# A change to a kernel

A Trainium2 kernel in raw Bass. Each change is traced through the code before it is run; then its result is given, and at the end why.

## The inputs

From the reference program:

~~~python
D_MODEL = 1024
BATCH = 1
SEQ = 256
DEPTH = 4
N_MIXERS = 3
EPS = 1e-6
SB_HEAD_DIM = 64
SB_HEADS = D_MODEL // SB_HEAD_DIM
Q_BLOCK = 128
CHUNK = 128
SG_WIDTH = D_MODEL
SG_GROUPS = 8
SG_HEAD_DIM = SG_WIDTH // SG_GROUPS
SSM_GROUP = 16
SSM_GROUPS = D_MODEL // SSM_GROUP
SSM_STATE = 64
DT_MIN = 1e-3
DT_MAX = 1e-1
D_FF = 2816
CONV_K = 3
N_A = (DEPTH + 2) // 3
N_B = (DEPTH + 1) // 3
N_C = DEPTH // 3
DEPTH_2 = 1
GRID_W = 64
CTX_LEN = 256
ROPE_THETA = 10000.0
V_HEAD_DIM = 128
QK_NOPE_DIM = 128
QK_ROPE_DIM = 64
Q_LORA_RANK = 256
KV_LORA_RANK = 256
MLA_HEADS = D_MODEL // (2 * V_HEAD_DIM)
MLA_WIDTH = MLA_HEADS * V_HEAD_DIM
QK_HEAD_DIM = QK_NOPE_DIM + QK_ROPE_DIM
HGRN_KEY_DIM = 128
HGRN_VAL_DIM = 128
HGRN_HEADS = D_MODEL // (2 * HGRN_VAL_DIM)
HGRN_WIDTH = HGRN_HEADS * HGRN_KEY_DIM
CHUNK_2 = 64
MIX_WIDTH = MLA_WIDTH + HGRN_HEADS * HGRN_VAL_DIM
IN_COLS = sum(IN_SIZES)
D_FF_2 = -(-8 * D_MODEL // (3 * 256)) * 256
_drawn_inputs = setup_inputs
def setup_inputs(seed=0):
    out = dict(first_inputs(seed))
    for name, value in second_inputs(seed + 1).items():
        if name != "x":
            out[name + "_2"] = value
    return out
def setup_inputs(seed=0):
    import zlib
    import numpy as np
    out = dict(_drawn_inputs(seed))
    spreads = {}
    factors = {'sg_norm_g': 2.915,
     'ssm_lam_re': 8.0,
     'ssm_log_dt': 2.725,
     'ssm_b_re': 3.581,
     'ssm_b_im': 3.573,
     'ssm_c_re': 3.613,
     'ssm_c_im': 3.474,
     'ffn_conv_b': 4.426,
     'ctx_2': 4.007,
     'g_norm_mix_2': 3.686,
     'g_norm_ffn_2': 3.736,
     'g_q_norm_2': 8.0,
     'w_uq_2': 2.977,
     'g_kv_norm_2': 8.0,
     'lb_fwd_2': 7.446,
     'lb_bwd_2': 8.0,
     'g_hgrn_norm_2': 8.0}
    for name, (base, spread) in spreads.items():
        noise = np.random.default_rng([zlib.crc32(name.encode()), seed]).standard_normal(out[name].shape)
        drawn = base * np.exp(spread * noise) if base else spread * noise
        out[name] = __import__('jax').numpy.asarray(drawn.astype(out[name].dtype))
    for name, factor in factors.items():
        out[name] = (out[name] * factor).astype(out[name].dtype)
    return out
~~~

## The kernel

This version passes the check below. Parts that the changes do not touch are left out, as marked.

~~~python
from contextlib import ExitStack
import numpy as np
import concourse.bass as bass
from concourse import mybir
F32 = mybir.dt.float32
R32 = mybir.dt.float32r
BF16 = mybir.dt.bfloat16
ALU = mybir.AluOpType
ACT = mybir.ActivationFunctionType
AX = mybir.AxisListType
P = 128
T = 256
D = 1024
KT = D // P
EPS = 1e-6
UNIT = 2048
RING = 3
FF = 2816
FT = FF // P
HEADS = 16
PLAN = [("qkv", 12), ("wo", 4), ("ffn", 33), ("sg", 8), ("wo", 4), ("ffn", 33), ("ssm", 4),
        ("mod", 8), ("glu", 8), ("ffn", 33), ("qkv", 12), ("wo", 4), ("ffn", 33),
        ("in2", 14), ("wo", 4), ("ffn", 33)]
STARTS = [sum(n for _, n in PLAN[:i]) for i in range(len(PLAN) + 1)]
UNITS = STARTS[-1]
MODS = (STARTS[7], 8),
ATT0, ATT1 = STARTS[0], STARTS[10]
LATE = tuple(range(8, 16)) + (16,) + tuple(range(8))
def split_index(u):
    return u - sum(min(max(u - m, 0), n) for m, n in MODS)
def unit_of(s):
    for m, n in MODS:
        if s >= m:
            s += n
    return s
def is_mod(u):
    return any(m <= u < m + n for m, n in MODS)
def parts(n, cut):
    return [(i, min(i + 2, n)) for i in range(0, n, 2)] if cut else [(0, n)]
def step5(s):
    return s % 2, s // 2
def quarters(d):
    first, second, whole = slice(0, CH // 2), slice(CH // 2, CH), slice(0, CH)
    return ((first, whole), (second, second)) if d == 0 else ((first, first), (second, whole))
def vector_columns():
    at, n = {}, 0
    for name, k in (("norm_g", 4 * 2 * KT), ("final_norm_g", KT), ("sg_norm_g", KT), ("ssm_d", KT),
                    ("conv", 4 * 2 * FT * 4), ("b_mod", 6 * KT), ("g_mix", KT), ("g_ffn", KT),
                    ("g_q", 2), ("g_kv", 2), ("lb_fwd", 8), ("lb_bwd", 8), ("g_on", 1),
                    ("g_final", KT), ("c", 2 * KT), ("eps", 1),
                    ("lam_re", 32), ("lam_im", 32), ("log_dt", 32)):
        at[name] = n
        n += k
    return at, n
VC, NVEC = vector_columns()
GAINS = VC["sg_norm_g"]
CI, CNU, CNO, CON, CMK, CTR, CRT, CTB, CRO = 0, 128, 256, 384, 512, 640, 768, 832, 896
NCST = 960
QHEADS = 4
NOPE, ROPE = 128, 64
CH = 64
IN0 = STARTS[13]
RAW_USED = (IN0 + 6, IN0 + 7)
ITEMS, OUT0 = IN0 + 8, IN0 + 14
class Tally:
    def __init__(self):
        self.u = 0
        self.s = 0
        self.pp = 0
        self.norm = 0
        self.op = 0
        self.up = 0
        self.hid = 0
        self.acc = 0
        self.att = 0
        self.xn = 0
        self.normed = 0
        self.wide = 0
        self.free = 0
        self.bank = 0
def program(nc, wst, mst, crow, vec, cst, xin, sgw, sgb, sbc, ctxin, ropes, out):
    with ExitStack() as ctx:
        def sb(name, shape, dt=F32):
            return ctx.enter_context(nc.sbuf_tensor(name, shape, dt))
        def sem(name):
            return ctx.enter_context(nc.semaphore(name))
        raw = sb("raw", [P, RING, UNIT])
        whi = sb("whi", [P, RING, UNIT], R32)
        wlo = sb("wlo", [P, RING, UNIT], R32)
        XH = sb("XH", [P, KT, 2 * T], R32)
        XL = sb("XL", [P, KT, 2 * T], R32)
        HH = sb("HH", [P, 2, T], R32)
        HL = sb("HL", [P, 2, T], R32)
        XT = sb("XT", [P, KT, T])
        AR = sb("AR", [P, 20480])
        VEC = sb("VEC", [P, NVEC])
        CST = sb("CST", [P, NCST])
        MKB = sb("MKB", [P, P], BF16)
        IDB = sb("IDB", [P, P], BF16)
        ZB = sb("ZB", [P, 512], BF16)
        MODV = sb("MODV", [P, 6 * KT, 2])
        MODG = sb("MODG", [P, 2, KT, 2])
        SM = sb("SM", [P, 512])
        PS = ctx.enter_context(nc.psum_tensor("PS", [P, 8, 512], F32))
        def ar(off, *shape):
            n = int(np.prod(shape))
            v = AR[:, off:off + n]
            if len(shape) == 2:
                return v.rearrange("p (a b) -> p a b", b=shape[1])
            if len(shape) == 3:
                return v.rearrange("p (a b c) -> p a b c", b=shape[1], c=shape[2])
            return v
        ident, negU, negones, ones = (CST[:, o:o + P] for o in (CI, CNU, CNO, CON))
        tril = CST[:, CTR:CTR + P]
        rt = CST[:, CRT:CRT + 64]
        def vcol(name, i):
            return VEC[:, VC[name] + i:VC[name] + i + 1]
        SCP = SM[:, 256:512].rearrange("p (k s) -> p k s", s=32)
        MROW = AR[:, 2048:2560]
        CROW = AR[:, 0:D]
        CSS, CRMS, CINV = (AR[:, 1840 + 2 * i:1842 + 2 * i] for i in range(3))
        ML = AR[:, 2048:4096], AR[:, 4096:6144]
        UA = ar(0, 2, 2, T)
        DG = AR[:, 1024:1280]
        SQ = ar(2048, KT, T)
        CA = ar(4096, 2, 2, T)
        SG = ar(5120, 2, T)
        HID = ar(5632, 2, T)
        RMS = SM[:, 0:T]
        RSTD = SM[:, T:2 * T]
        RSTX = AR[:, 1280:1536]
        B0 = 6144
        XN = ar(B0, KT, T)
        GG, GX = ar(1536, KT, 2), AR[:, 1552:1560]
        R1, I1, R11, R2, I2, I12 = (AR[:, 1560 + 2 * i:1562 + 2 * i] for i in range(6))
        DG1 = AR[:, 1576:1832]
        RMSC, RCOL = SM[:, 248:250], SM[:, 250:252]
        QK = ar(B0, 2 * KT, T)
        V = ar(B0 + 4096, 2, D)
        ZC = ar(B0 + 6144, 2, 768)
        EX = ar(B0 + 7680, 2, 768)
        LN = ar(B0 + 9216, 2, 768)
        SP = ar(B0 + 10752, 2, 768)
        WB = ar(B0 + 12288, 2, 768)
        GV = ar(B0, 2, D)
        GU = ar(B0 + 2048, KT, T)
        GS = ar(B0 + 4096, KT, T)
        GW = ar(B0 + 6144, 8, P)
        GB = ar(B0 + 7168, 8, P)
        GJ = ar(B0 + 8192, 2, D)
        TC = ar(B0 + 12288, 32, 64)
        TS = ar(B0 + 10240, 32, 64)
        MG = ar(B0 + 4096, 32, 64)
        U5 = ar(B0 + 6144, KT, T)
        CRE = ar(B0 + 8192, 32, 32)
        CIM = ar(B0 + 9216, 32, 32)
        BX = [[ar(B0 + 2048 * (1 - ph) + 1024 * ri, KT, P) for ri in range(2)] for ph in range(2)]
        C2RE, C2IM = ar(4096, 32, 32), ar(5120, 32, 32)
        C2D = [ar(B0 + 7168 + 512 * i, 32, 16) for i in range(2)]
        SBC = ar(B0 + 2048, 32, 64)
        PHT = ar(4096, 32, 64)
        PHN = ar(2048, 32, 64)
# ... lines 163 to 212 left out
        names = ["const_in", "vec_in", "x_in", "sg_in", "s5_in", "w_hi", "w_lo", "w_used", "pp_taken",
# ... lines 214 to 228 left out
        S = {n: sem(n) for n in names}
# ... lines 230 to 232 left out
        def _(sp):
# ... lines 234 to 241 left out
            def load(u0, j, it=None):
# ... lines 243 to 245 left out
                if is_mod(before):
                    sp.wait_ge(S["w_used"], before + 1 + step)
                else:
                    sp.wait_ge(S["w_lo"], split_index(before) + 1 + step)
                    if before in RAW_USED:
                        sp.wait_ge(S["w_used"], before + 1)
# ... lines 252 to 292 left out
        def _(act):
            t = Tally()
            def split_hi(s, it=None):
# ... lines 296 to 298 left out
                if s >= RING:
                    act.wait_ge(S["w_used"], unit_of(s - RING) + 1 + RING * step)
# ... lines 301 to 305 left out
            def used(u, step=0):
                act.wait_ge(S["w_used"], u + 1 + step)
# ... lines 308 to 325 left out
            def norm(shift=None, at=0):
                rms()
                for k in range(KT):
                    act.wait_ge(S["xn_ready"], t.xn + 1)
                    t.xn += 1
                    if shift is None:
                        act.activation(XH[:, k, at:at + T], XN[:, k, :], ACT.Copy).then_inc(S["op_hi"], 1)
                    else:
                        sh = MODV[:, shift[0] + k, shift[1]:shift[1] + 1]
                        act.activation(XH[:, k, at:at + T], XN[:, k, :], ACT.Identity, bias=sh)\
# ... lines 336 to 346 left out
            def scales():
                ahead(t.u)
                act.wait_ge(S["col_sum"], t.free + 1)
                act.activation(RMSC, PS[:, 6, 0:2], ACT.Sqrt, bias=vcol("eps", 0), scale=1.0 / D)\
                    .then_inc(S["rmsc_ready"], 1)
                t.free += 1
                if t.free == 8:
# ... lines 354 to 380 left out
            def ffn(layer, conv=True, aside=None, tail=None, then=None):
                u0, q0, up0, hid0 = t.u, t.pp, t.up, t.hid
                def up(j, it=None):
# ... lines 384 to 395 left out
                    else:
                        act.wait_ge(S["w_used"], u + 1 + 3 * k)
                        act.activation(SG[:, j % 2, :], PS[:, 4 + (q0 + j) % 2, T:2 * T], ACT.Silu)\
                            .then_inc(S["silu_ready"], 1)
                def hidden(h, it=None):
                    k = 0 if it is None else it
                    act.wait_ge(S["hid_ready"] if conv else S["pp_taken"], (up0 if conv else q0) + 2 * h + 2 + 2 * k)
                    if h > 0:
                        act.wait_ge(S["w_used"], u0 + 2 + 3 * h + 3 * k)
                    act.activation(HH[:, :, :], HID, ACT.Copy).then_inc(S["hh_ready"], 1)
                if conv:
                    scales()
# ... lines 408 to 449 left out
            def attention(i):
                scales()
# ... lines 452 to 457 left out
                act.wait_ge(S["rcol_ready"], t.free)
# ... lines 459 to 489 left out
            def gating(i):
                scales()
                act.wait_ge(S["rcol_ready"], t.free)
# ... lines 493 to 540 left out
            def state_space(i):
                scales()
# ... lines 543 to 769 left out
        def _(dve):
# ... lines 771 to 781 left out
            def used(u):
                dve.wait_ge(S["w_used"], u + 1)
# ... lines 784 to 791 left out
            def norm(g, src=XT, shift=None, at=0):
                rstd()
                for k in range(KT + 1):
# ... lines 795 to 797 left out
                    if k >= 1:
                        m = k - 1
                        if shift is None:
                            low(XL[:, m, at:at + T], XN[:, m, :], XH[:, m, at:at + T], t.op + k)
                        else:
                            dve.wait_ge(S["op_hi"], t.op + k)
                            sh = MODV[:, shift[0] + m, shift[1]:shift[1] + 1]
                            dve.scalar_tensor_tensor(XL[:, m, at:at + T], XN[:, m, :], sh,
                                                     XH[:, m, at:at + T].bitcast(F32), ALU.add, ALU.subtract)\
# ... lines 807 to 812 left out
            def scales():
                ahead(t.u)
                dve.wait_ge(S["rmsc_ready"], t.free + 1)
                dve.reciprocal(RCOL, RMSC).then_inc(S["rcol_ready"], 1)
                dve.wait_ge(S["rcol_ready"], t.free + 1)
# ... lines 818 to 820 left out
                if t.free == 7:
                    dve.wait_ge(S["ctx_rms"], 1)
                    dve.reciprocal(CINV, CRMS).then_inc(S["ctx_inv"], 1)
                dve.wait_ge(S["row_sum"], t.free + 1)
                dve.tensor_copy(RSTD, PS[:, 6, T:2 * T]).then_inc(S["rstd_row"], 1)
                dve.wait_ge(S["rstd_row"], t.free + 1)
                t.free += 1
                if t.free == 8:
# ... lines 829 to 943 left out
            def ffn(layer, conv=True, aside=None, then=None):
                u0, q0, up0, hid0 = t.u, t.pp, t.up, t.hid
                def take(j, it=None):
# ... lines 947 to 949 left out
                    dve.wait_ge(S["w_used"], u + 1 + 3 * k)
# ... lines 951 to 982 left out
                if conv:
                    scales()
# ... lines 985 to 1039 left out
            def attention(i):
                scales()
# ... lines 1042 to 1100 left out
            def gating(i):
                scales()
# ... lines 1103 to 1159 left out
            def state_space(i):
                scales()
# ... lines 1162 to 1242 left out
                dve.wait_ge(S["w_used"], sum(MODS[0]))
# ... lines 1244 to 1265 left out
            def last_mixer():
# ... lines 1267 to 1308 left out
                def context_sums(d, part):
# ... lines 1310 to 1312 left out
                    for h in (2 * part, 2 * part + 1):
                        for half in range(2):
                            lo = P * ((1 - half) if d == 0 else half)
                            first = lo + P - 1 if d == 0 else lo
                            before = first + 1 if d == 0 else first - 1
# ... lines 1318 to 1335 left out
                def differences(d):
                    b = CB[d].rearrange("p h (c t) -> p (h c) t", t=CH)
                    mid, end = (CH // 2, 0) if d else (CH // 2 - 1, CH - 1)
                    for tt, at in ((GL[d][:, 1], mid), (GL[d][:, 0], end)):
                        ins = dve.tensor_tensor(tt.rearrange("p h (c t) -> p (h c) t", t=CH), b,
                                                b[:, :, at:at + 1].broadcast_to([P, 16, CH]), ALU.subtract)
                        if at == mid:
# ... lines 1343 to 1426 left out
                def masked(d):
                    a4 = PS[:, 2 + 2 * d:4 + 2 * d, :].rearrange("p b (h q) -> p b h q", h=4)
                    for e in (1 - d, d):
# ... lines 1430 to 1433 left out
                        for rows, cols in quarters(d):
                            rr = slice(r.start + rows.start, r.start + rows.stop)
                            cc = slice(r.start + cols.start, r.start + cols.stop)
                            ins = dve.tensor_tensor(
                                ATS[d][rr, :, :, cc], a4[rr, :, :, cc],
                                mask[rows, cols].unsqueeze(1).unsqueeze(1).broadcast_to([CH // 2, 2, 4, cols.stop - cols.start]),
# ... lines 1440 to 1473 left out
                for mp in range(4):
                    ahead(t.u)
                    used(t.u)
                    for m in (2 * mp, 2 * mp + 1):
                        b = PS[:, 4 + t.pp % 2, (m % 2) * T:(m % 2 + 1) * T]
                        ins = dve.scalar_tensor_tensor(XT[:, m, :], b, MODV[:, 2 * KT + m, 0:1], XT[:, m, :],
                                                       ALU.mult, ALU.add)
                    ins.then_inc(S["pp_taken"], 1)
                    t.u += 1
                    t.pp += 1
            dve.memset(ZB[:, :], 0.0).then_inc(S["setup"], 1)
            dve.wait_ge(S["const_in"], 16)
            dve.tensor_copy(IDB[:, :], ident).then_inc(S["setup"], 1)
            dve.tensor_copy(MKB[:, :], CST[:, CMK:CMK + P]).then_inc(S["setup"], 1)
            dve.wait_ge(S["gain_in"], 16)
            for k in range(KT):
                if k == 4:
                    split_lo(0)
                    t.s += 1
                fresh_low(0, k)
            t.op += KT
            dve.wait_ge(S["vec_in"], 16)
            link(dve.tensor_scalar(LR, LR, -1e-4, None, ALU.min))
            link(dve.tensor_tensor(DEN, LR, LR, ALU.mult))
            link(dve.tensor_tensor(DENI, LI, LI, ALU.mult))
            link(dve.tensor_tensor(DEN, DEN, DENI, ALU.add))
            dve.reciprocal(DEN, DEN).then_inc(S["s5_den"], 1)
            attention(1)
            ffn(0, then=2)
            gating(3)
            ffn(1, then=4)
            state_space(5)
            ffn(2, then=6)
            attention(7)
            gains_twice()
            ffn(3, aside=context_operand)
            t.op += KT
            norm_twice()
            last_mixer()
            norm(mod_gain(1, 0), XT, (3 * KT, 0))
            ffn(0, conv=False)
            norm_stream("g_final")
        @block.tensor
        def _(pe):
            t = Tally()
            def product(dst, stat, mov, first, last, **kw):
                (sh, sl), (mh, ml) = stat, mov
                pe.matmul(dst, sh, mh, start=first, stop=False, **kw)
                pe.matmul(dst, sh, ml, start=False, stop=False, **kw)
                return pe.matmul(dst, sl, mh, start=False, stop=last, **kw)
            def w(slot, a, b):
                return whi[:, slot, a:b], wlo[:, slot, a:b]
            def x(k, a=0, b=T):
                return XH[:, k, a:b], XL[:, k, a:b]
            def modulation(g, bank):
                pe.wait_ge(w_loaded[t.u % RING], 16 * (t.u // RING + 1))
                for k in range(KT):
                    mm = pe.matmul(PS[32 * (g // 2):32 * (g // 2) + 32, bank, (g % 2) * 256:(g % 2) * 256 + 256],
                                   SCP[:, k, :], raw[:, t.u % RING, k * 256:(k + 1) * 256],
                                   start=(k == 0), stop=(k == KT - 1))
                mm.then_inc(S["w_used"], 1)
                t.u += 1
            def modulation_turned(n, bank):
                pe.wait_ge(S["mod_rows"], n + 1)
                rows = ident.rearrange("p (q r) -> p q r", r=32)[:, :, 0:2]
                for c in range(4):
                    mm = pe.matmul(PS[:, bank, 8 * c:8 * c + 8], MROW[:, c * P:(c + 1) * P], rows,
                                   start=True, stop=True)
                mm.then_inc(S["mod_sum"], 1)
            def fresh_bank():
                if t.pp >= 2:
                    pe.wait_ge(S["pp_taken"], t.pp - 1)
                t.pp += 1
                return 4 + (t.pp - 1) % 2
            def operand(first, k, per=1):
                if first and k % per == 0:
                    pe.wait_ge(S["op_lo"], t.op + k // per + 1)
            def unit_ready(u):
                pe.wait_ge(S["w_lo"], split_index(u) + 1)
                return split_index(u) % RING
# ... lines 1554 to 1559 stand in the diff
                        mm = product(PS[:, b, m * T:(m + 1) * T], w(slot, k * 256 + m * P, k * 256 + m * P + P),
                                     x(k, at, at + T), k == 0, k == KT - 1)
                        scale_sums(scales, m, k)
                mm.then_inc(S["w_used"], 1)
                t.u += 1
# ... lines 1565 to 1570 stand in the diff
                        mm = product(PS[:, b, c * 256:(c + 1) * 256], x(k, c * P, (c + 1) * P),
                                     w(slot, k * 256, (k + 1) * 256), k == 0, k == KT - 1)
                        scale_sums(scales, c, k)
                mm.then_inc(S["w_used"], 1)
                t.u += 1
            def scale_sums(unit, m, k):
                if (unit, m, k) == (0, 1, 3):
                    pe.wait_ge(S["square_sum"], t.free + 1)
                    for c in range(2):
                        for i in range(2):
# ... lines 1581 to 1587 stand in the diff
                                       start=True, stop=True)
                    mm.then_inc(S["row_sum"], 1)
                    t.free += 1
                if (unit, m, k, t.free) == (1, 1, 5, 8):
                    pe.wait_ge(S["ctx_diag"], 1)
                    for c in range(2):
                        mm = pe.matmul(PS[:, 6, c * P:(c + 1) * P], ones, DG[:, c * P:(c + 1) * P], start=True, stop=True)
                    mm.then_inc(S["ctx_row"], 1)
            def sums(mp):
                pe.wait_ge(S["sq_ready"], 4 * t.norm + mp + 1)
                for k in (2 * mp, 2 * mp + 1):
                    mm = pe.matmul(PS[:, 6, 0:T], ones, SQ[:, k, :], start=(k == 0), stop=(k == KT - 1))
                if mp == 3:
                    mm.then_inc(S["norm_sum"], 1)
                    t.norm += 1
            def sums_twice():
                kw = dict(skip_group_check=True)
                pe.wait_ge(S["gains2"], 1)
                pe.matmul(PS[:, 6, :], ZB[:, 0:P], ZB[:, :], start=True, stop=False, **kw)
                for mp in range(4):
                    pe.wait_ge(S["sq_ready"], 4 * t.norm + mp + 1)
                    for k in (2 * mp, 2 * mp + 1):
                        for c in range(2):
                            mm = pe.matmul(PS[:, 6, c:4:2], SQ[:, k, c * P:(c + 1) * P], GG[:, k, :],
                                           start=False, stop=(k == KT - 1), **kw)
                mm.then_inc(S["norm_sum"], 1)
                t.norm += 1
                for n, (dg, row) in enumerate(((DG, PS[:, 6, T:2 * T]), (DG1, PS[:, 7, 0:T]))):
                    pe.wait_ge(S["row_diag"], n + 1)
                    for c in range(2):
                        mm = pe.matmul(row[:, c * P:(c + 1) * P], ones, dg[:, c * P:(c + 1) * P], start=True, stop=True, **kw)
                    mm.then_inc(S["row_twice"], 1)
            def begin(ks, per, at):
                if ks[0] == 0:
                    t.bank = fresh_bank()
                    pe.matmul(PS[:, t.bank, :], ZB[:, 0:P], ZB[:, :], start=True, stop=False, skip_group_check=True)
                slot = unit_ready(t.u)
                for m in range(2):
                    for k in ks:
                        operand(m == 0, k, per)
                        mm = product(PS[:, t.bank, m * T:(m + 1) * T], w(slot, k * 256 + m * P, k * 256 + m * P + P),
                                     x(k, at, at + T), False, k == KT - 1, skip_group_check=True)
                if ks[-1] == KT - 1:
                    mm.then_inc(S["w_used"], 1)
                    t.u += 1
            def residual(per):
                for mp in range(4):
                    if mp == 0 and per == 2:
                        begin(range(6), per, T)
                        begin(range(6, KT), per, T)
                    else:
                        features(mp == 0, per, T)
                t.op += KT // per
            def ffn(aside=None, free=True, then=True):
                u0, q0, hid0 = t.u, t.pp, t.hid
                def up(j, it=None):
                    k = 0 if it is None else it
                    u = u0 + 2 + 3 * (j // 2 - 1) + j % 2 if j >= 2 else u0 + j
                    if q0 + j >= 2:
                        pe.wait_ge(S["pp_taken"], q0 + j - 1 + 2 * k)
                    pe.wait_ge(S["w_lo"], split_index(u) + 1 + 3 * k)
                    slot = split_index(u) % RING
                    for m in range(2):
                        for kt in range(KT):
                            operand(it is None and j == 0 and m == 0, kt)
                            mm = product(PS[:, 4 + (q0 + j) % 2, m * T:(m + 1) * T],
                                         w(slot, kt * 256 + m * P, kt * 256 + m * P + P),
                                         x(kt), kt == 0, kt == KT - 1)
                            if free and it is None:
                                scale_sums(j, m, kt)
                    mm.then_inc(S["w_used"], 1)
                def down(h, it=None, last=False):
                    k = 0 if it is None else it
                    u = u0 + 4 + 3 * h
                    if last:
                        u = u0 + 3 * FT // 2 - 1
                    pe.wait_ge(S["hl_ready"], hid0 + h + 1 + k)
                    pe.wait_ge(S["w_lo"], split_index(u) + 1 + 3 * k)
                    slot = split_index(u) % RING
                    for m in range(KT):
                        for i in range(2):
                            mm = product(PS[:, m // 2, (m % 2) * T:(m % 2 + 1) * T],
                                         w(slot, i * D + m * P, i * D + m * P + P),
                                         (HH[:, i, :], HL[:, i, :]), False, last and i == 1,
                                         skip_group_check=True)
                        if last and m in (1, 3, 5):
                            mm.then_inc(S["acc_ready"], 1)
                    mm.then_inc(S["w_used"], 1)
                if t.acc:
                    pe.wait_ge(S["acc_taken"], t.acc)
                for b in range(4):
                    pe.matmul(PS[:, b, :], ZB[:, 0:P], ZB[:, :], start=True, stop=False, skip_group_check=True)
# ... lines 1680 to 1696 left out
            def attention():
                for n in range(8):
                    features(n == 0, scales=n)
# ... lines 1700 to 1704 left out
                kw = dict(skip_group_check=True)
                for p in range(10):
                    if p < 8:
# ... lines 1708 to 1714 left out
                        for first, last, queries in ((0, P, slice(0, T)), (P, T, slice(P, T))):
                            for i in range(2):
                                rows = slice(64 * i, 64 * i + 64)
                                o = 2 * first
                                mm = pe.matmul(PS[:, 2 * r + i, o:o + T - first], QK[rows, KT + p, first:last],
                                               QK[rows, p, queries], start=False, stop=True, **kw)
# ... lines 1721 to 1745 left out
            def gating():
                for n in range(4):
                    tokens(n == 0, scales=n)
# ... lines 1749 to 1763 left out
            def last_mixer():
# ... lines 1765 to 1771 left out
                def unit(kind, first=False):
                    b = pair()
                    slot = unit_ready(t.u)
                    if kind == "tokens":
                        for blk in range(4):
                            for k in range(KT):
                                mm = product(PS[:, b + blk // 2, (blk % 2) * 256:(blk % 2) * 256 + 256],
                                             x(k, blk * P, (blk + 1) * P), w(slot, k * 256, (k + 1) * 256),
                                             k == 0, k == KT - 1)
                    else:
                        n = 2 * T if kind == "both" else T
                        for m in range(2):
                            dst = PS[:, b + m, :] if kind == "both" else PS[:, b, m * T:(m + 1) * T]
                            for k in range(KT):
                                operand(first and m == 0, k)
                                mm = product(dst, w(slot, k * 256 + m * P, k * 256 + m * P + P), x(k, 0, n),
                                             k == 0, k == KT - 1)
                    mm.then_inc(S["w_used"], 1)
# ... lines 1790 to 1795 left out
                unit("both", True)
                t.op += KT
                unit("one")
                csum(0, 512)
                unit("both")
                csum(1, T)
                unit("both")
                for i in range(2):
                    unit("both")
                b = pair()
                slot = unit_ready(t.u)
                for k in range(KT):
                    product(PS[0:64, b, :], w(slot, 64 * k, 64 * k + 64), x(k, 0, 512), k == 0, k == KT - 1)
# ... lines 1809 to 1811 left out
                for h in range(QHEADS):
                    for part, rows in ((0, P), (1, 64)):
                        for k in range(2):
                            c = 512 + 768 * k + (P * h if part == 0 else 512 + 64 * h)
                            mm = pe.matmul(PS[0:rows, 2 * part + h // 2, (h % 2) * T:(h % 2 + 1) * T],
                                           rw[:, c:c + rows], CQ[:, k, :], start=(k == 0), stop=(k == 1))
                mm.then_inc(S["w_used"], 1)
# ... lines 1819 to 1821 left out
                for i in range(4):
# ... lines 1823 to 1832 left out
                    mm.then_inc(S["kv_part"] if i < 3 else S["w_used"], 1)
# ... lines 1834 to 1870 left out
                for i in range(10):
                    item(i)
                    if i < 8:
                        if i % 2 == 0:
                            b = pair()
                            slot = unit_ready(t.u)
                        for k in range(KT):
                            m = i % 2
                            mm = product(PS[:, b, m * T:(m + 1) * T], w(slot, k * 256 + m * P, k * 256 + m * P + P), x(k),
                                         k == 0, k == KT - 1)
                        if i % 2:
                            mm.then_inc(S["w_used"], 1)
                            t.u += 1
                unit("tokens")
# ... lines 1885 to 1892 left out
                unit("tokens")
# ... lines 1894 to 1904 left out
                kw = dict(skip_group_check=True)
                for b in range(2):
                    pe.matmul(PS[:, b, :], ZB[:, 0:P], ZB[:, :], start=True, stop=False, **kw)
                def scores(d):
                    pe.wait_ge(S["qk_ready"], d + 1)
                    for c in range(4):
                        e = 64 * (c % 2)
                        for h in range(4):
                            for rows, cols in quarters(d):
                                mm = pe.matmul(
                                    PS[e + rows.start:e + rows.stop, 2 + 2 * d + c // 2,
                                       h * P + e + cols.start:h * P + e + cols.stop],
                                    KA[d][:, h, CH * c + rows.start:CH * c + rows.stop],
# ... lines 1918 to 1965 left out
                for part in range(2):
                    for n in range(2):
                        b = 4 + (t.pp + n) % 2
                        slot = unit_ready(t.u + n)
                        if part == 0:
                            pe.matmul(PS[:, b, :], ZB[:, 0:P], ZB[:, :], start=True, stop=False, **kw)
                        for k in range(4 * part, 4 * part + 4):
                            if part and n == 0 and k % 2 == 0:
                                pe.wait_ge(S["op_lo"], t.op + k // 2)
                            for m in range(2):
                                mm = product(PS[:, b, m * T:(m + 1) * T], w(slot, k * 256 + m * P, k * 256 + m * P + P),
                                             x(k), False, k == KT - 1, **kw)
                        if part:
                            mm.then_inc(S["w_used"], 1)
# ... lines 1980 to 2001 left out
            def direct():
                for k in range(KT):
                    for ri, cm in enumerate((CRE, CIM)):
                        for q in range(4):
                            mm = pe.matmul(PS[32 * q:32 * q + 32, 7, 32 * k:32 * k + 32], XB[0][ri][:, 4 * k + q, :],
                                           cm[:, 4 * k + q, :], start=(ri == 0), stop=(ri == 1), skip_group_check=True)
                mm.then_inc(S["s5_k0"], 1)
            def state_space():
                for n in range(4):
                    features(n == 0, scales=n)
# ... lines 2012 to 2020 left out
                def inputs(b):
                    if b:
                        pe.wait_ge(S["bu_mult"], 2 * b)
                    for kk in range(2):
                        k = 2 * b + kk
                        for ri in range(2):
                            o = 256 * ri + 128 * kk
                            for ph in range(2):
                                for q in range(4):
                                    rows = slice(32 * q, 32 * q + 32)
                                    mm = pe.matmul(PS[:, q, o:o + 128], BX[1 - ph][ri][rows, k, :], U5[rows, k, ph:T:2],
                                                   start=(ph == 0), stop=(ph == 1), skip_group_check=True)
                    mm.then_inc(S["bu_ready"], 1)
                def outputs(s):
# ... lines 2035 to 2037 left out
                    kw = dict(skip_group_check=True)
                    if c == 0:
                        if b >= 2:
                            pe.wait_ge(S["y5_sum"], b - 1)
                        pe.matmul(bank, ZB[:, 0:P], ZB[:, :], start=True, stop=False, **kw)
# ... lines 2043 to 2076 left out
                for mp in range(4):
                    if mp:
                        features(at=T)
                    if mp == 0:
                        modulation_turned(0, 7)
                    features(at=T)
# ... lines 2083 to 2095 left out
            ffn(free=False, then=False)
# ... lines 2097 to 2229 left out
def kernel(**inputs):
# ... lines 2231 to 2249 left out
    rows = lambda w: w.reshape(-1, P, w.shape[1]).transpose(1, 0, 2).reshape(P, -1)
# ... lines 2251 to 2253 left out
    stream += [col(256, 256), col(0, 256), col(2112, 512), col(2624, 512),
               _np.concatenate([rows(win[:, 512:576]), rows(uq)], axis=1)[None], rows(ukv)[None],
# ... lines 2256 to 2309 left out
~~~

## The check

Each version is built for the chip and then run in the instruction-level simulator with its race detector on. The run must end, and the outputs must be finite and agree with the reference within bounds. A version can fail by a data race, a semaphore race, a deadlock, NaN or inf, wrong values, a read of memory that it has not written, or a refusal by the build. The simulator fills memory that was never written with NaN and refuses most reads of bytes that still belong to an earlier tile.

## Change 1, to the kernel above

~~~diff
--- before.py
+++ after.py
@@ -1554,6 +1554,17 @@
             def features(first=False, per=1, at=0, scales=None):
                 b = fresh_bank()
                 slot = unit_ready(t.u)
+                if first and scales == 0:
+                    pe.matmul(PS[:, b, :], ZB[:, 0:P], ZB[:, :], start=True, stop=False, skip_group_check=True)
+                    for k in range(KT):
+                        operand(True, k, per)
+                        for m in range(2):
+                            mm = product(PS[:, b, m * T:(m + 1) * T], w(slot, k * 256 + m * P, k * 256 + m * P + P),
+                                         x(k, at, at + T), False, k == KT - 1, skip_group_check=True)
+                    mm.then_inc(S["w_used"], 1)
+                    scale_sums(0, 1, 3)
+                    t.u += 1
+                    return
                 for m in range(2):
                     for k in range(KT):
                         operand(first and m == 0, k, per)
@@ -1565,6 +1576,17 @@
             def tokens(first=False, scales=None):
                 b = fresh_bank()
                 slot = unit_ready(t.u)
+                if first:
+                    pe.matmul(PS[:, b, :], ZB[:, 0:P], ZB[:, :], start=True, stop=False, skip_group_check=True)
+                    for k in range(KT):
+                        operand(True, k)
+                        for c in range(2):
+                            mm = product(PS[:, b, c * 256:(c + 1) * 256], x(k, c * P, (c + 1) * P),
+                                         w(slot, k * 256, (k + 1) * 256), False, k == KT - 1, skip_group_check=True)
+                    mm.then_inc(S["w_used"], 1)
+                    scale_sums(0, 1, 3)
+                    t.u += 1
+                    return
                 for c in range(2):
                     for k in range(KT):
                         operand(first and c == 0, k)
@@ -1581,7 +1603,7 @@
                             mm = pe.matmul(PS[:, 6, c:c + 1], SQ[:, i, c * P:(c + 1) * P], ones[:, 0:1],
                                            start=(i == 0), stop=(i == 1))
                     mm.then_inc(S["col_sum"], 1)
-                if (unit, m, k) == (1, 0, 3):
+                if (unit, m, k) == ((1, 0, 3) if t.free % 2 else (1, 1, 0)):
                     pe.wait_ge(S["diag_ready"], t.free + 1)
                     for c in range(2):
                         mm = pe.matmul(PS[:, 6, T + c * P:T + (c + 1) * P], ones, DG[:, c * P:(c + 1) * P],
~~~

### Trace

1. Hunk by hunk, no judgement.
 - Hunk 1 (`features`): for `first and scales == 0` it adds a zeroing matmul of `ZB` into bank `b`, a k-outer, m-inner loop with `start=False`, `w_used` +1, then `scale_sums(0, 1, 3)`, `t.u += 1` and a return. It touches bank 4 or 5, `XH`/`XL`, `whi`/`wlo`, `ZB`, `op_lo`, `w_used`, and through `scale_sums` bank 6 with `square_sum` and `col_sum`.
 - Hunk 2 (`tokens`): the same for `first`, with token halves c and x as the stationary operand.
 - Hunk 3 (`scale_sums`): the trigger for the row sum changes from the fixed `(1, 0, 3)` to `(1, 0, 3) if t.free % 2 else (1, 1, 0)`. It touches `diag_ready`, `row_sum`, `DG`, bank 6 columns T to 2T, and `t.free`.

2. Hunk 1, the `ZB` read. In the first mixer (`attention(1)` on the DVE side) this is now an early read of `ZB`. Is the memset done? The DVE issues `dve.memset(ZB[:, :], 0.0)` first, then later `split_lo(0)` in the `k == 4` trip. PE issues `slot = unit_ready(t.u)`, which waits `w_lo` >= 1, before the zeroing matmul. The body of `split_lo` is left out; if it raises `w_lo` as its name says, the memset is earlier on the same strict-FIFO VectorE queue. The Trainium skill describes that queue as strict FIFO, though it warns that a following DVE instruction may see a stale tail. Between the two stand the two copies, the `const_in` and `gain_in` waits and four `fresh_low` calls. Nothing printed speaks against this read.

3. Hunk 1, accumulation. Two column ranges now accumulate in one bank alternately. Could one range's start clear the other's bits? The Trainium skill's PSUM page says a `first_mm` matmul clears the bits of the whole bank on the quadrants written. Here only the `ZB` matmul has `start=True`. It writes all 512 columns on 128 partitions, so every bit is set over zeros, and all 48 product matmuls (8 k, 2 m, 3 each) have first False. They add onto zero. The sums of m = 0 and m = 1 are right.

4. Hunk 1, waits. For k = 0, `operand(True, 0, 1)` waits `op_lo` >= `t.op` + 1; for k = 3, `t.op` + 4; for k = 7, `t.op` + 8. Both m trips follow their wait. The bank is guarded by `fresh_bank`, which waits `pp_taken` >= `t.pp - 1` before any reuse. `w_used` sits on the last matmul, and matmuls complete in program order. These close.

5. Hunk 1, `scale_sums(0, 1, 3)`. Its first condition is `(unit, m, k) == (0, 1, 3)`, so `col_sum` is raised once, after unit 0 instead of inside it. ACT waits `col_sum` >= `t.free` + 1 after `ahead(t.u)`. `w_used` for unit 0 is raised before that wait, so the later position takes nothing from the weight splits. With (0, 1, 3) the row test cannot match, since its unit is 1. One call, one increment.

6. Hunk 2. `tokens(n == 0, scales=n)` in `gating` is the shown caller with `first`; its unit 0 takes the new path. Operands keep their roles: x stationary with 128 columns, w moving with 256. The bank halves 0:256 and 256:512 are zeroed as in step 3. Legal and complete.

7. Hunk 3 in a mixer. PE `t.free` starts at 0. In `attention`, unit 1 reaches (1, 1, 0) with `t.free` = 0: it waits `diag_ready` >= 1, raises `row_sum`, and sets `t.free` = 1. The trips (1, 1, 1) to (1, 1, 7) now compare with (1, 0, 3), which has already passed. A single firing.

8. Hunk 3 in `ffn`. `up(j)` calls `scale_sums(j, m, kt)` on every trip when `free and it is None`. The condition is evaluated anew on each call, and `t.free += 1` is inside the branch. Does the parity flip bring a second match? After `attention`, `t.free` = 1. At j = 0, (0, 1, 3) raises `col_sum` to 2. At j = 1:
 - (1, 0, 0) to (1, 0, 2): no match.
 - (1, 0, 3): odd, match. It waits `diag_ready` >= 2, raises `row_sum` to 2, `t.free` becomes 2.
 - (1, 0, 4) to (1, 0, 7): `t.free` is even, the target is (1, 1, 0), no match.
 - (1, 1, 0): even, match again. It emits `pe.wait_ge(S["diag_ready"], t.free + 1)`, that is >= 3.

9. Can `diag_ready` reach 3 there? The incrementing line is left out, but `DG` is built per call of `scales()`, whose chain is shown: `col_sum`, then `rmsc_ready`, then `rcol_ready`, each counted by `t.free` + 1. The third round belongs to `gating(3)`. It needs `col_sum` >= 3, which PE raises only in the first unit of `gating`, behind the wait at which PE now stands. PE issues in order, so the wait is never met if one increment comes per round, as the counts 1 to 8 require. DVE and ACT then stall on `w_used` and `pp_taken` for j = 1.

10. Is j = 1 surely run with `it is None`? In the old code `row_sum` for an `ffn` came only from (1, 0, 3) under that same guard, and DVE `scales()` waits for `row_sum` on each round. So that call exists, and its m = 1, kt = 0 trip follows. The test on `t.free` 8 at (1, 1, 5) also shows the count is even right after the fourth `ffn` row sum, which confirms the parity.

11. Weighing. The new mixer paths hold on the printed lines; their riskiest access is the early `ZB` read, behind `unit_ready`. The parity test matches twice in the first `ffn`, on every schedule, and leaves PE waiting for a diagonal whose own inputs PE must still produce. The forecast is a deadlock in `ffn(0)`, before any output.

Verdict before the run: it deadlocks (chance of passing: 4 in 100).

### Result

The version deadlocked.

~~~text
DeadlockException: Deadlock detected!
simulate(): machine quiescent with 53 timeline(s) still parked — deadlock:
  core 0 I-11885: parked on SemWait { wait: SyncWait { sync_type: semaphore, id: 124, ant_name: Some("square"), wait_mode: sem_ge_imm, wait_value: Some(10), wait_reg: None }, receive_overhead_ns: 35 }
  core 0 I-12136: parked on SemWait { wait: SyncWait { sync_type: semaphore, id: 106, ant_name: Some("w_lo"), wait_mode: sem_ge_reg, wait_value: None, wait_reg: Some("SP_tmp_116") }, receive_overhead_ns: 0 }
  core 0 I-2444: parked on SemWait { wait: SyncWait { sync_type: semaphore, id: 107, ant_name: Some("w_used"), wait_mode: sem_ge_imm, wait_value: Some(18), wait_reg: None }, receive_overhead_ns: 7 }
[cut]
~~~

## Trying a fix

Step 8 found it. The wait for `w_used` >= 18 fits the first `ffn`: unit 17, its j = 1, never finishes after the second match at (1, 1, 0). The cut message hides the `diag_ready` wait. A trigger fixed by the caller is needed, since `t.free` changes inside the branch.

~~~diff
--- before.py
+++ after.py
@@ -1596,5 +1596,5 @@
                 mm.then_inc(S["w_used"], 1)
                 t.u += 1
-            def scale_sums(unit, m, k):
+            def scale_sums(unit, m, k, row=(1, 1, 0)):
                 if (unit, m, k) == (0, 1, 3):
                     pe.wait_ge(S["square_sum"], t.free + 1)
@@ -1604,5 +1604,5 @@
                                            start=(i == 0), stop=(i == 1))
                     mm.then_inc(S["col_sum"], 1)
-                if (unit, m, k) == ((1, 0, 3) if t.free % 2 else (1, 1, 0)):
+                if (unit, m, k) == row:
                     pe.wait_ge(S["diag_ready"], t.free + 1)
                     for c in range(2):
@@ -1677,5 +1677,5 @@
                                          x(kt), kt == 0, kt == KT - 1)
                             if free and it is None:
-                                scale_sums(j, m, kt)
+                                scale_sums(j, m, kt, (1, 0, 3))
                     mm.then_inc(S["w_used"], 1)
                 def down(h, it=None, last=False):
~~~

Each pass over unit 1 now meets one fixed trigger: (1, 1, 0) in the mixers and (1, 0, 3) in `ffn`. So `row_sum` rises once per round, and `t.free` reaches 8 before (1, 1, 5) of the fourth `ffn`. The remaining risk is a fault the deadlock hid: the new `tokens` path first run in `gating`, or an unprinted caller of `scale_sums`. None has printed evidence against it, so a pass is likely. Chance of passing: 85 in 100.

The patched version passed the check.

The passing run confirms that a trigger fixed by the caller cures the deadlock, and that the check accepts the patched version, which was not run on a chip. The printed part of the message shows no wait on `diag_ready`; that PE was parked there is inferred from the code. The patch adds no wait and gives up no part of the change: mixers keep (1, 1, 0) and `ffn` keeps (1, 0, 3). The two accumulation paths and the row trigger passed together, so no hunk is proven alone. No other printed place repeats the slip.

## Why change 1 failed

A trigger that must match once per round must not match again after its own branch has changed a value that it reads. The condition reads `t.free`, and its own branch raises `t.free`; the builder's Python evaluates it again at every call. Before the change the constant `(1, 0, 3)` could match only once in a pass over unit 1, whatever the counter held.

On a chip the same in-order wait would hang too (not run); the Trainium skill's hang page names unsatisfiable semaphore waits as a cause.

The trace in hindsight. The forecast was right, and step 8 decided it. Step 7 is right that the mixer fires once, since (1, 0, 3) has passed by the time the count is odd. The 48 product matmuls of step 3 are also right.

The end of step 9 is not supported for ACT: with `conv` the printed `hidden` waits on `hid_ready`, not `pp_taken`, and the rest of ACT's `up` code is left out. Step 9 also rested on the left-out line that raises `diag_ready`, and step 2 on the body of `split_lo`. The patched version changes only how the trigger is chosen, and its pass supports the double match as the fault. It keeps the new accumulation paths and the early `ZB` read, so the check accepts those too.

To carry over. When a trigger in an unrolled loop depends on a counter that the triggered branch itself raises, walk the remaining trips with the new value and count the matches per round; a second match emits a wait one round too early.
